# A change to a kernel

A Trainium2 kernel in Tile. Each change is traced through the code before it is run; then its result is given, and at the end why.

## The inputs

From the reference program:

~~~python
D_MODEL = 2048
BATCH = 1
SEQ = 256
DEPTH = 1
DEC_BATCH = 8
DEC_SEQ = 8
PAST_LEN = 2048
PAGE_SIZE = 128
META_TOKENS = 16
D_INNER = 2 * D_MODEL
SSD_HEAD_DIM = 64
SSD_HEADS = D_INNER // SSD_HEAD_DIM
SSD_STATE = 128
SSD_GROUPS = 8
SSD_CONV_W = 4
SSD_CHUNK = 128
SSD_CONV_DIM = D_INNER + 2 * SSD_GROUPS * SSD_STATE
SC_WIDTH = D_MODEL
SC_CONV_W = 3
PROJ_COLS = D_INNER + SSD_CONV_DIM + SSD_HEADS + 4 * SC_WIDTH + 2 * D_MODEL
EPS = 1e-6
kernel_name = "hybrid_ssd_shortconv_gated_decode_step"
_drawn_inputs = setup_inputs
def setup_inputs(seed: int = 0) -> dict:
    key = jax.random.key(seed)
    ks = jax.random.split(key, 24)
    f32 = jnp.float32
    nrm = lambda k, shp, s: jax.random.normal(k, shp, f32) * s
    dt0 = jnp.exp(jax.random.uniform(ks[10], (DEPTH, SSD_HEADS), f32,
                                     np.log(1e-3).astype(np.float32), np.log(1e-1).astype(np.float32)))
    dt_bias = dt0 + jnp.log(-jnp.expm1(-dt0))
    return {
        "x_prompt": nrm(ks[0], (BATCH, SEQ, D_MODEL), 1.0),
        "x_sample": nrm(ks[1], (DEC_BATCH, DEC_SEQ, D_MODEL), 1.0),
        "state_ssd_conv": nrm(ks[2], (DEPTH, DEC_BATCH, SSD_CONV_W - 1, SSD_CONV_DIM), 1.0),
        "state_ssm": nrm(ks[3], (DEPTH, DEC_BATCH, SSD_HEADS, SSD_HEAD_DIM, SSD_STATE), 0.5),
        "state_sconv": nrm(ks[4], (DEPTH, DEC_BATCH, SC_CONV_W - 1, SC_WIDTH), 1.0),
        "meta_tokens": nrm(ks[5], (META_TOKENS, D_MODEL), 1.0),
        "norm_w": 1.0 + nrm(ks[6], (DEPTH, D_MODEL), 0.02),
        "w_in": nrm(ks[7], (DEPTH, D_MODEL, PROJ_COLS), D_MODEL ** -0.5),
        "ssd_conv_w": nrm(ks[8], (DEPTH, SSD_CONV_W, SSD_CONV_DIM), SSD_CONV_W ** -0.5),
        "ssd_conv_b": nrm(ks[9], (DEPTH, SSD_CONV_DIM), 0.02),
        "dt_bias": dt_bias,
        "a_log": jnp.log(jax.random.uniform(ks[11], (DEPTH, SSD_HEADS), f32, 1.0, 16.0)),
        "d_skip": 1.0 + nrm(ks[12], (DEPTH, SSD_HEADS), 0.1),
        "ssd_norm_w": 1.0 + nrm(ks[13], (DEPTH, D_INNER), 0.02),
        "w_ssd_out": nrm(ks[14], (DEPTH, D_INNER, D_MODEL), D_INNER ** -0.5),
        "sconv_w": nrm(ks[15], (DEPTH, SC_CONV_W, SC_WIDTH), SC_CONV_W ** -0.5),
        "w_sconv_out": nrm(ks[16], (DEPTH, SC_WIDTH, D_MODEL), SC_WIDTH ** -0.5),
        "w_o": nrm(ks[17], (DEPTH, D_MODEL, D_MODEL), D_MODEL ** -0.5),
        "final_norm_w": 1.0 + nrm(ks[18], (D_MODEL,), 0.02),
    }
def setup_inputs(seed=0):
    import zlib
    import numpy as np
    out = dict(_drawn_inputs(seed))
    spreads = {}
    factors = {}
    for name, (base, spread) in spreads.items():
        noise = np.random.default_rng([zlib.crc32(name.encode()), seed]).standard_normal(out[name].shape)
        drawn = base * np.exp(spread * noise) if base else spread * noise
        out[name] = __import__('jax').numpy.asarray(drawn.astype(out[name].dtype))
    for name, factor in factors.items():
        out[name] = (out[name] * factor).astype(out[name].dtype)
    return out
~~~

## The kernel

This version passes the check below.

~~~python
from contextlib import ExitStack
import concourse.bass as bass
import concourse.tile as tile
from concourse import mybir
from concourse._compat import with_exitstack
F32 = mybir.dt.float32
F32R = mybir.dt.float32r
AF = mybir.ActivationFunctionType
ALU = mybir.AluOpType
PSUM = bass.MemoryType.PSUM
P = 128
T = 336
META = 16
TV = T - META
DM = 2048
KT = DM // P
NB = 8
NG = 8
NH = 64
HP = 64
EPS = 1e-6
NSTEP = 22
C_ID, C_U, C_M1, C_UQ, C_M1Q, C_ONE = 0, 128, 256, 384, 464, 544
C_SE, C_SY, C_SEG = 672, 800, 880
C_ALL = 888
V_CW, V_CB, V_NW, V_SNW, V_SCW, V_FW, V_D = 0, 192, 240, 256, 288, 336, 352
V_ALL = 384
def fb(ap):
    return ap.bitcast(F32)
def bc(ap, shape):
    return ap.to_broadcast(shape)
@with_exitstack
def tile_hybrid_step(ctx, tc, xT, w1, w2, wdt, wso, wsc, wo, cmask, vec, hvec, convst, sconvst, h0T,
                     yT, convo, ssmp, ssms, sconvo):
    nc = tc.nc
    mult, add, sub = ALU.mult, ALU.add, ALU.subtract
    keep = ctx.enter_context(tc.tile_pool(name="keep", bufs=1))
    wp = ctx.enter_context(tc.tile_pool(name="wp", bufs=3))
    ps = ctx.enter_context(tc.tile_pool(name="ps", bufs=2, space=PSUM))
    dr = ctx.enter_context(tc.tile_pool(name="dr", bufs=1, space=bass.MemoryType.DRAM))
    ac_d = [dr.tile([NH, n], F32, name=f"ac_d{c}") for c, n in enumerate((P, P, 80))]
    mb_d = dr.tile([KT, P, TV], F32, name="mb_d")
    sg_d = dr.tile([KT, P, TV], F32, name="sg_d")
    xq_d = [dr.tile([80, 4, 512], F32, name=f"xq_d{i}") for i in range(2)]
    bq_d = [dr.tile([80, 4, P], F32, name=f"bq_d{i}") for i in range(2)]
    V = keep.tile([P, V_ALL], F32, name="V")
    CR = keep.tile([P, C_ALL], F32R, name="CR")
    HV = keep.tile([NH, 2], F32, name="HV")
    SCS = keep.tile([P, KT, 9, 2], F32, name="SCS")
    ya = keep.tile([P, KT, T], F32, name="ya")
    hhi = keep.tile([P, KT, T], F32R, name="hhi")
    hlo = keep.tile([P, KT, T], F32R, name="hlo")
    CM = fb(CR)
    ident = CM[:, C_ID:C_ID + P]
    ones = CM[:, C_ONE:C_ONE + P]
    m1R, m1qR, onesR = CR[:, C_M1:C_M1 + P], CR[:80, C_M1Q:C_M1Q + 80], CR[:, C_ONE:C_ONE + P]
    uR, uqR = CR[:, C_U:C_U + P], CR[:80, C_UQ:C_UQ + 80]
    U, UQ = CM[:, C_U:C_U + P], CM[:80, C_UQ:C_UQ + 80]
    mhalf = keep.tile([P, 1], F32, name="mhalf")
    nc.vector.memset(mhalf, -0.5)
    def col(base, i):
        return V[:, base + i:base + i + 1]
    def wblk(src, n=1024):
        raw = wp.tile([P, 1024], F32, name="wraw")
        nc.sync.dma_start(raw[:, :n], src)
        hi = wp.tile([P, 1024], F32R, name="whi")
        nc.scalar.activation(hi[:, :n], raw[:, :n], AF.Copy)
        lo = wp.tile([P, 1024], F32R, name="wlo")
        nc.vector.tensor_tensor(lo[:, :n], raw[:, :n], fb(hi[:, :n]), sub)
        return hi, lo
    def mm(out, hi, lo, xh, xl, base, nk, k0, first, last, m=P):
        for k in range(nk):
            w = hi[:, base + k * m:base + k * m + m]
            nc.tensor.matmul(out, w, xh(k0 + k), start=first and k == 0, stop=False)
            nc.tensor.matmul(out, w, xl(k0 + k), start=False, stop=False)
        for k in range(nk):
            w = lo[:, base + k * m:base + k * m + m]
            nc.tensor.matmul(out, w, xh(k0 + k), start=False, stop=last and k == nk - 1)
    def unit(src, xh, xl, n):
        pt = ps.tile([P, 512], F32, name="pj")
        for half in range(2):
            hi, lo = wblk(src[:, half * 1024:half * 1024 + 1024])
            mm(pt[:, :n], hi, lo, xh, xl, 0, 8, half * 8, half == 0, half == 1)
        return pt[:, :n]
    def proj(src, t0):
        return unit(src, lambda k: hhi[:, k, t0:T], lambda k: hlo[:, k, t0:T], T - t0)
    def rstd(pool, sums, t0, inv, eps):
        nt, w = T - t0, T // 3
        spans = [(a, a + w) for a in (0, w, nt - w)]
        pt_ = ps.tile([P, 512], F32, name="ms")
        for c, (a, b) in enumerate(spans):
            for i, sq in enumerate(sums):
                nc.tensor.matmul(pt_[:w, c:c + 1], sq[:, a:b], ones[:, 0:1],
                                 start=i == 0, stop=i == len(sums) - 1)
        m = pool.tile([P, 3], F32, name="rs_m", bufs=1)
        r = pool.tile([P, 3], F32, name="rs_r", bufs=1)
        nc.vector.tensor_scalar(m[:w], pt_[:w, 0:3], inv, eps, mult, add)
        nc.gpsimd.tensor_tensor(r[:w], m[:w], bc(mhalf[:w], [w, 3]), ALU.pow)
        yield
        pb_ = ps.tile([P, 512], F32, name="ms")
        for c, (a, b) in enumerate(spans):
            dg = pool.tile([P, P], F32, name="rs_d", tag="cbm", bufs=2)
            nc.vector.tensor_scalar(dg[:w, :w], ident[:w, :w], r[:w, c:c + 1], None, mult)
            nc.tensor.matmul(pb_[:, a:b], ones[:w, :], dg[:w, :w], start=True, stop=True)
        yield
        return pb_[:, :nt]
    def eights(ap, w=8):
        return ap.rearrange("p (b t) -> p b t", t=w)
    def run(gen):
        while True:
            try:
                next(gen)
            except StopIteration as e:
                return e.value
    act = keep.tile([P, 3, NH], F32, name="act")
    dtt = keep.tile([P, 3, NH], F32, name="dtt")
    tet = keep.tile([P, 3, NH], F32, name="tet")
    eat = keep.tile([P, 3, NH], F32, name="eat")
    eaY = keep.tile([P, NH], F32, name="eaY")
    cdec = keep.tile([P, 2, NH], F32, name="cdec")
    decS = keep.tile([P, NB, NH], F32, name="decS")
    CH = ((0, P), (P, P), (2 * P, 80))
    with tc.tile_pool(name="pa", bufs=2) as pa:
        nc.sync.dma_start(V, vec)
        nc.sync.dma_start(ya[:, 0:2, :], xT[:, 0:2, :])
        wb = [[wblk(w2[16][:, 0:1024])], []]
        nc.sync.dma_start(ya[:, 2:4, :], xT[:, 2:4, :])
        nc.sync.dma_start(ya[:, 4:8, :], xT[:, 4:8, :])
        wb[1].append(wblk(w2[32][:, 0:1024]))
        nc.sync.dma_start(ya[:, 8:12, :], xT[:, 8:12, :])
        wb[0].append(wblk(w2[16][:, 1024:2048]))
        nc.sync.dma_start(ya[:, 12:16, :], xT[:, 12:16, :])
        wb[1].append(wblk(w2[32][:, 1024:2048]))
        nc.gpsimd.tensor_scalar(V[:, V_CW:V_CW + 240], V[:, V_CW:V_CW + 240], 0.5, None, mult)
        nc.gpsimd.tensor_scalar(V[:, V_SCW:V_SCW + 48], V[:, V_SCW:V_SCW + 48], 0.5, None, mult)
        uhi = pa.tile([P, KT, T], F32R, name="uhi", tag="vhi", bufs=1)
        ulo = pa.tile([P, KT, T], F32R, name="ulo", tag="vlo", bufs=1)
        for k in range(KT):
            nc.scalar.activation(uhi[:, k, :], ya[:, k, :], AF.Copy, scale=col(V_NW, k))
            nc.vector.scalar_tensor_tensor(ulo[:, k, :], ya[:, k, :], col(V_NW, k), fb(uhi[:, k, :]), mult, sub)
        pu = [ps.tile([P, 512], F32, name="pj") for _ in range(2)]
        for half in range(2):
            for k in range(8):
                for i in range(2):
                    hi, lo = wb[i][half]
                    kk = 8 * half + k
                    for j, (w, x) in enumerate(((hi, uhi), (hi, ulo), (lo, uhi))):
                        nc.tensor.matmul(pu[i][:, :T - 14], w[:, k * P:k * P + P], x[:, kk, 14:],
                                         start=kk == 0 and j == 0, stop=kk == 15 and j == 2)
        def uproj(src, t0):
            return unit(src, lambda k: uhi[:, k, t0:T], lambda k: ulo[:, k, t0:T], T - t0)
        def conv_in(j, pr, pre=None, fac=None):
            c_s = pa.tile([P, T - 14], F32, name="c_s")
            if fac is None:
                nc.scalar.activation(c_s, pre[0] if pre else pr(w2[16 + j], 14), AF.Copy)
            else:
                nc.vector.tensor_tensor(c_s, pr(w2[16 + j], 14), fac, mult)
            ph = pre[1] if pre else pr(w2[32 + j], 14)
            up = pa.tile([P, 338], F32, name="up")
            ups = eights(up[:, 258:338], 10)
            nc.vector.tensor_tensor(up[:, :258], c_s[:, :258], ph[:, :258], mult)
            nc.vector.tensor_tensor(ups[:, :, 2:10], eights(c_s[:, 258:]), eights(ph[:, 258:]), mult)
            return up, ups
        def conv_out(j, up, ups, z, b):
            nc.gpsimd.tensor_copy(ups[:, :, 0:2], SCS[:, j, 1:9, :])
            nc.gpsimd.tensor_copy(SCS[:, j, 0, :], up[:, 256:258])
            nc.gpsimd.tensor_copy(SCS[:, j, 1:9, :], ups[:, :, 8:10])
            uc = pa.tile([P, 336], F32, name="uc")
            nc.vector.tensor_scalar(uc, up[:, 0:336], col(V_SCW, 3 * j), None, mult)
            nc.vector.scalar_tensor_tensor(uc, up[:, 1:337], col(V_SCW, 3 * j + 1), uc, mult, add)
            nc.vector.scalar_tensor_tensor(uc, up[:, 2:338], col(V_SCW, 3 * j + 2), uc, mult, add)
            z = z()
            th = pa.tile([P, TV], F32, name="thz")
            nc.scalar.activation(th, z, AF.Tanh, scale=0.5)
            nc.vector.scalar_tensor_tensor(th, th, 1.0, z, add, mult)
            nc.vector.tensor_tensor(th, th, b(), mult)
            nc.vector.tensor_tensor(th[:, :256], th[:, :256], uc[:, :256], mult)
            nc.vector.tensor_tensor(eights(th[:, 256:]), eights(th[:, 256:]), eights(uc[:, 256:336], 10)[:, :, 2:10],
                                    mult)
            return th
        up0, ups0 = conv_in(0, None, [p[:, :T - 14] for p in pu])
        sacc = pa.tile([P, T], F32, name="sacc", bufs=1)
        for k in range(KT):
            sq = pa.tile([P, T], F32, name="sq") if k else sacc
            nc.scalar.activation(sq, ya[:, k, :], AF.Square)
            if k:
                nc.vector.tensor_tensor(sacc, sacc, sq, add)
        def consts(a, b):
            craw = wp.tile([P, 1024], F32, name="craw", tag="wraw")
            nc.sync.dma_start(craw[:, :b - a], cmask[:, a:b])
            nc.vector.tensor_copy(CR[:, a:b], craw[:, :b - a])
        consts(0, C_SE)
        rs = run(rstd(pa, [sacc], 0, 1.0 / DM, EPS))
        rsb = pa.tile([P, T], F32, name="rsb", bufs=1)
        nc.scalar.activation(rsb, rs, AF.Copy)
        rs2 = pa.tile([P, T], F32, name="rs2", bufs=1)
        nc.vector.tensor_tensor(rs2, rsb, rs, mult)
        def scaled(w, name, **kw):
            f = pa.tile([P, TV], F32, name=name, **kw)
            nc.vector.tensor_tensor(f, uproj(w, META), rsb[:, META:], mult)
            return f
        zf = [scaled(w2[48], "zf", bufs=1)]
        bf = [scaled(w2[0], "bf", bufs=1)]
        u1 = conv_in(1, uproj, fac=rs2[:, 14:])
        zf.append(scaled(w2[49], "zf1", tag="sq"))
        bf.append(scaled(w2[1], "bf1", tag="sq"))
        nc.sync.dma_start(SCS, sconvst)
        for k in range(KT):
            hf = ya[:, k, :]
            nc.vector.scalar_tensor_tensor(hf, hf, col(V_NW, k), rsb, mult, mult)
            nc.scalar.activation(hhi[:, k, :], hf, AF.Copy)
            nc.vector.tensor_tensor(hlo[:, k, :], hf, fb(hhi[:, k, :]), sub)
        nc.vector.tensor_tensor(up0[:, :258], up0[:, :258], rs2[:, 14:272], mult)
        nc.vector.tensor_tensor(ups0[:, :, 2:10], ups0[:, :, 2:10], eights(rs2[:, 272:]), mult)
        vhi = pa.tile([P, KT, TV], F32R, name="vhi", bufs=1)
        vlo = pa.tile([P, KT, TV], F32R, name="vlo", bufs=1)
        for j in range(KT):
            u = (up0, ups0) if j == 0 else u1 if j == 1 else conv_in(j, proj)
            if j == 3:
                nc.sync.dma_start(HV, hvec)
                consts(C_SE, C_ALL)
            th = conv_out(j, *u, lambda: zf[j] if j < len(zf) else proj(w2[48 + j], META),
                          lambda: bf[j] if j < len(bf) else proj(w2[j], META))
            nc.scalar.activation(vhi[:, j, :], th, AF.Copy)
            nc.vector.tensor_tensor(vlo[:, j, :], th, fb(vhi[:, j, :]), sub)
        nc.sync.dma_start(sconvo, SCS)
        def tables(pt):
            hi, lo = wblk(wdt)
            pd = ps.tile([P, 512], F32, name="pj")
            mm(pd[:NH, :T], hi, lo, lambda k: hhi[:, k, :], lambda k: hlo[:, k, :], 0, 16, 0, True, True, m=NH)
            yield
            x = pt.tile([NH, T], F32, name="x", bufs=1)
            nc.vector.tensor_scalar(x, pd[:NH, :T], HV[:, 0:1], None, add)
            na = pt.tile([NH, 1], F32, name="na", bufs=1)
            nc.scalar.activation(na, HV[:, 1:2], AF.Exp)
            ax = pt.tile([NH, T], F32, name="ax", bufs=1)
            nc.vector.tensor_scalar(ax, x, -1.0, None, mult)
            nc.vector.tensor_tensor(ax, ax, x, ALU.min)
            e = pt.tile([NH, T], F32, name="e", bufs=1)
            nc.scalar.activation(e, ax, AF.Exp)
            d = pt.tile([NH, T], F32, name="d", bufs=1)
            nc.vector.tensor_scalar(d, e, 2.0, None, add)
            nc.vector.reciprocal(d, d)
            s = pt.tile([NH, T], F32, name="s", bufs=1)
            nc.vector.tensor_tensor(s, e, d, mult)
            s2 = pt.tile([NH, T], F32, name="s2", bufs=1)
            nc.vector.tensor_tensor(s2, s, s, mult)
            acc = pt.tile([NH, T], F32, name="acc", bufs=1)
            nc.vector.tensor_scalar(acc, s2, 2.0 / 17.0, None, mult)
            for n in (15, 13, 11, 9, 7, 5, 3):
                nc.vector.scalar_tensor_tensor(acc, acc, 2.0 / n, s2, add, mult)
            nc.vector.scalar_tensor_tensor(acc, acc, 2.0, s, add, mult)
            dt = pt.tile([NH, T], F32, name="dt", bufs=1)
            nc.vector.scalar_tensor_tensor(dt, x, 0.0, acc, ALU.max, add)
            la = pt.tile([NH, T], F32, name="la", bufs=1)
            nc.vector.tensor_scalar(la, dt, na, -1.0, mult, mult)
            lah = pt.tile([P, 3, NH], F32R, name="lah", bufs=1)
            lal = pt.tile([P, 3, NH], F32R, name="lal", bufs=1)
            acT = pt.tile([NH, T], F32, name="acT", bufs=1)
            yield
            yield
            for c, (t0, n) in enumerate(CH):
                pp = ps.tile([P, 512], F32, name="ms")
                nc.tensor.transpose(pp[:n, 0:NH], dt[:, t0:t0 + n], ident[:NH, :NH])
                nc.tensor.transpose(pp[:n, NH:2 * NH], la[:, t0:t0 + n], ident[:NH, :NH])
                nc.vector.tensor_copy(dtt[:n, c, :], pp[:n, 0:NH])
                laf = pt.tile([P, NH], F32, name="laf")
                nc.vector.tensor_copy(laf[:n], pp[:n, NH:2 * NH])
                nc.vector.tensor_copy(lah[:n, c, :], laf[:n])
                nc.vector.tensor_tensor(lal[:n, c, :], laf[:n], fb(lah[:n, c, :]), sub)
                yield
                pe = ps.tile([P, 512], F32, name="ms")
                m1_, u_ = (m1R, uR) if c < 2 else (m1qR, uqR)
                for o, mk in ((0, m1_), (NH, u_)):
                    nc.tensor.matmul(pe[:n, o:o + NH], mk, lah[:n, c, :], start=True, stop=False)
                    nc.tensor.matmul(pe[:n, o:o + NH], mk, lal[:n, c, :], start=False, stop=True)
                nc.scalar.activation(tet[:n, c, :], pe[:n, 0:NH], AF.Exp)
                nc.scalar.activation(eat[:n, c, :], pe[:n, NH:2 * NH], AF.Exp)
                nc.vector.tensor_copy(act[:n, c, :], pe[:n, NH:2 * NH])
                pa_ = ps.tile([P, 512], F32, name="ms")
                nc.tensor.matmul(pa_[:NH, :n], lah[:n, c, :], u_, start=True, stop=False)
                nc.tensor.matmul(pa_[:NH, :n], lal[:n, c, :], u_, start=False, stop=True)
                nc.vector.tensor_copy(acT[:, t0:t0 + n], pa_[:NH, :n])
                nc.sync.dma_start(ac_d[c][:, :n], acT[:, t0:t0 + n])
                if c:
                    r = P if c == 1 else 16
                    pc = ps.tile([P, 512], F32, name="ms")
                    nc.tensor.matmul(pc[:, :NH], onesR[:r, :], lah[:r, c, :], start=True, stop=False)
                    nc.tensor.matmul(pc[:, :NH], onesR[:r, :], lal[:r, c, :], start=False, stop=True)
                    nc.scalar.activation(cdec[:, c - 1, :], pc[:, :NH], AF.Exp)
                yield
            seg = CM[:80, C_SEG:C_SEG + NB].unsqueeze(2)
            pc = ps.tile([P, 512], F32, name="ms")
            for i, l in enumerate((lah, lal)):
                rr = pt.tile([80, NB, NH], F32R, name=f"rr{i}", bufs=1)
                nc.gpsimd.tensor_tensor(rr, bc(seg, [80, NB, NH]),
                                        bc(fb(l[:80, 2, :]).unsqueeze(1), [80, NB, NH]), mult)
                nc.tensor.matmul(pc, onesR[:80, :], rr.rearrange("p b h -> p (b h)"), start=i == 0, stop=i == 1)
            nc.scalar.activation(decS.rearrange("p b h -> p (b h)"), pc, AF.Exp)
            pc = ps.tile([P, 512], F32, name="ms")
            nc.tensor.matmul(pc[:, 0:NH], CM[:80, C_SE:C_SE + P], eat[:80, 2, :], start=True, stop=True)
            nc.vector.tensor_copy(eaY, pc[:, 0:NH])
            yield
        tab = tables(pa)
        for m in range(KT):
            pg = proj(w2[80 + m], META)
            th = pa.tile([P, TV], F32, name="thg", tag="thz")
            nc.scalar.activation(th, pg, AF.Tanh, scale=0.5)
            py = unit(wsc[m], lambda k: vhi[:, k, :], lambda k: vlo[:, k, :], TV)
            nc.vector.scalar_tensor_tensor(th, th, 1.0, py, add, mult)
            nc.sync.dma_start(mb_d[m], th)
            next(tab, None)
        for _ in tab:
            pass
    def hv(ap, g):
        return ap[:, 8 * g:8 * g + 8].unsqueeze(2)
    with tc.tile_pool(name="pb", bufs=2) as pb:
        pads = [pb.tile([P, 363], F32, name=f"pad{i}", bufs=1) for i in range(2)]
        for pd_ in pads:
            nc.vector.memset(pd_[:, 0:3], 0.0)
        npad = [0]
        CZ = pb.tile([P, 256], F32, name="CZ", bufs=1)
        nc.gpsimd.memset(CZ, 0.0)
        czs = CZ.rearrange("p (q w) -> p q w", w=64)
        def conv_tile(src, j, t0, out, cs):
            pp = proj(src, t0)
            pad = pads[npad[0] % 2]
            npad[0] += 1
            smp = pad[:, 275:363].rearrange("p (b t) -> p b t", t=11)
            nc.scalar.activation(pad[:, 3 + t0:275], pp[:, :272 - t0], AF.Copy)
            nc.scalar.activation(smp[:, :, 3:11], pp[:, 272 - t0:].rearrange("p (b t) -> p b t", t=8), AF.Copy)
            nc.gpsimd.tensor_copy(smp[:, :, 0:3], cs[:, 1:9, :])
            nc.gpsimd.tensor_copy(cs[:, 0, :], pad[:, 272:275])
            nc.gpsimd.tensor_copy(cs[:, 1:9, :], smp[:, :, 8:11])
            i0 = META if t0 else 0
            acc = pb.tile([P, 360], F32, name="cacc")
            nc.scalar.activation(acc[:, i0:], pad[:, i0:360], AF.Identity, bias=col(V_CB, j), scale=col(V_CW, 4 * j))
            for k in range(1, 4):
                nc.vector.scalar_tensor_tensor(acc[:, i0:], pad[:, i0 + k:360 + k], col(V_CW, 4 * j + k),
                                               acc[:, i0:], mult, add)
            th = pb.tile([P, 360], F32, name="cth", bufs=1)
            nc.scalar.activation(th[:, i0:], acc[:, i0:], AF.Tanh)
            nc.vector.scalar_tensor_tensor(out[:, i0:272], th[:, i0:272], 1.0, acc[:, i0:272], add, mult)
            nc.vector.scalar_tensor_tensor(
                out[:, 272:].rearrange("p (b t) -> p b t", t=8),
                th[:, 272:360].rearrange("p (b t) -> p b t", t=11)[:, :, 3:11], 1.0,
                acc[:, 272:360].rearrange("p (b t) -> p b t", t=11)[:, :, 3:11], add, mult)
        def conv_units(g, st):
            cs = pb.tile([P, 6, 9, 3], F32, name="cs")
            nc.sync.dma_start(cs, convst[:, g])
            BT = st["BT"] = pb.tile([P, T], F32, name="BT")
            conv_tile(w1[64 + g], 32 + g, 0, BT, cs[:, 4])
            yield
            CT = st["CT"] = pb.tile([P, T], F32, name="CT")
            conv_tile(w1[72 + g], 40 + g, 12, CT, cs[:, 5])
            nc.gpsimd.memset(CT[:, 0:META], 0.0)
            yield
            xs = st["xs"] = pb.tile([P, 4, T], F32, name="xs")
            for t in range(4):
                conv_tile(w1[32 + 4 * g + t], 4 * g + t, 0, xs[:, t, :], cs[:, t])
                yield
            nc.sync.dma_start(convo[:, g], cs)
        def z_units(g, st):
            st["zs"] = []
            for t in range(4):
                pz = proj(w1[4 * g + t], META)
                z = pb.tile([P, TV], F32, name="zs", bufs=4)
                nc.scalar.activation(z, pz, AF.Tanh, scale=0.5)
                nc.vector.scalar_tensor_tensor(z, z, 1.0, pz, add, mult)
                st["zs"].append(z)
                yield
        def big(tag, bufs, dt=F32):
            return pb.tile([P, 512], dt, name=tag, bufs=bufs)
        def split(ap, w=HP):
            return ap.rearrange("p (h e) -> p h e", e=w)
        def ssd(g, st):
            BT, CT, xs = st["BT"], st["CT"], st["xs"]
            for s_ in range(2):
                nc.gpsimd.tensor_copy(czs[:, :, 40 * s_:40 * s_ + 8],
                                      CT[:, 272:336].rearrange("p (q w) -> p q w", w=16)[:, :, 8 * s_:8 * s_ + 8])
            h0, h0t = [], []
            ys = [pb.tile([P, T], F32, name="ys", bufs=4) for _ in range(4)]
            W, xdt, xe, bt, cbm, hst = ([None] * 3 for _ in range(6))
            W[0], W[1] = (pb.tile([P, 8, P], F32, name="W") for _ in range(2))
            W[2] = pb.tile([P, 8, 80], F32, name="W2", bufs=1)
            E = pb.tile([P, 8, P], F32, name="E", bufs=1)
            E2 = pb.tile([P, 8, META], F32, name="E2", bufs=1)
            for c, (t0, n) in enumerate(CH):
                nc.sync.dma_start(W[c], ac_d[c][8 * g:8 * g + 8, :].partition_broadcast(P))
            def rows(c):
                t0, n = CH[c]
                pp = ps.tile([P, 512], F32, name="ms")
                for t in range(4):
                    nc.tensor.transpose(pp[:n, t * P:t * P + P], xs[:, t, t0:t0 + n], ident)
                pq = ps.tile([P, 512], F32, name="ms")
                nc.tensor.transpose(pq[:n, 0:P], BT[:, t0:t0 + n], ident)
                nc.tensor.matmul(pq[:n, P:P + n], BT[:, t0:t0 + n], CT[:, t0:t0 + n], start=True, stop=True)
                xdt[c] = big("xdt", 3)
                nc.vector.tensor_tensor(split(xdt[c][:n]), split(pp[:n]), bc(hv(dtt[:n, c, :], g), [n, 8, HP]), mult)
                bt[c] = pb.tile([P, P], F32, name="bt", bufs=3)
                nc.scalar.activation(bt[c][:n], pq[:n, 0:P], AF.Copy)
                cbm[c] = pb.tile([P, P], F32, name="cbm")
                nc.vector.tensor_tensor(cbm[c][:n, :n], pq[:n, P:P + n], U if c < 2 else UQ, mult)
            def decay(c):
                n, w = CH[c][1], W[c]
                if c == 1:
                    nc.scalar.activation(E, w, AF.Exp)
                if c == 2:
                    nc.scalar.activation(E2, w[:, :, :META], AF.Exp)
                for h in range(8):
                    nc.vector.tensor_scalar(w[:n, h, :n], w[:n, h, :n], act[:n, c, 8 * g + h:8 * g + h + 1], 0.0,
                                            sub, ALU.min)
                nc.scalar.activation(w[:n, :, :n], w[:n, :, :n], AF.Exp)
            def weights(c):
                n, w = CH[c][1], W[c]
                nc.vector.tensor_tensor(w[:n, :, :n], w[:n, :, :n], bc(cbm[c][:n, :n].unsqueeze(1), [n, 8, n]), mult)
                xe[c] = big("xe", 2)
                nc.gpsimd.tensor_tensor(split(xe[c][:n]), split(xdt[c][:n]), bc(hv(tet[:n, c, :], g), [n, 8, HP]), mult)
                if c == 1:
                    nc.gpsimd.tensor_tensor(E, E, bc(CT[:, P:2 * P].unsqueeze(1), [P, 8, P]), mult)
                if c == 2:
                    nc.gpsimd.tensor_tensor(E2, E2, bc(CT[:, 2 * P:272].unsqueeze(1), [P, 8, META]), mult)
            def carry(c):
                hst[c] = hn = big("hst", 2)
                if c:
                    nc.gpsimd.tensor_tensor(split(hn), split(hst[c - 1]), bc(hv(cdec[:, c - 1, :], g), [P, 8, HP]),
                                            mult)
            def state(c, lhs, rhs, tag):
                if tag == "yb":
                    pst = ps.tile([P, 2, 512], F32, name=tag, bufs=1)[:, 0, :]
                else:
                    pst = ps.tile([P, 512], F32, name=tag)
                nc.tensor.matmul(pst, lhs, rhs, start=True, stop=True)
                if c:
                    nc.vector.tensor_tensor(hst[c], hst[c], pst, add)
                else:
                    nc.scalar.activation(hst[c], pst, AF.Copy)
            def shrink(b0, b1):
                for b in range(b0, b1):
                    nc.gpsimd.tensor_tensor(split(h0[b]), split(h0[b]), bc(hv(decS[:, b, :], g), [P, 8, HP]), mult)
            rows(0)
            yield
            decay(0)
            yield
            rows(1)
            for u in range(4):
                h = pb.tile([P, 2, 512], F32, name="h0", bufs=4)
                nc.sync.dma_start(h, h0T[g, :, 2 * u:2 * u + 2, :])
                h0 += [h[:, 0, :], h[:, 1, :]]
                h0t.append(h)
            yield
            weights(0)
            yield
            decay(1)
            yield
            carry(0)
            state(0, bt[0], xe[0], "sg")
            rows(2)
            yield
            carry(1)
            weights(1)
            yield
            decay(2)
            yield
            state(1, bt[1], xe[1], "sg")
            po = ps.tile([P, 512], F32, name="ms")
            for s_ in range(2):
                for q in range(4):
                    nc.tensor.matmul(po[32 * q:32 * q + 32], CZ[:, 64 * q + 32 * s_:64 * q + 32 * s_ + 32],
                                     h0[2 * q + s_], start=s_ == 0, stop=s_ == 1)
            yield
            weights(2)
            yo = big("xe", 2)
            nc.vector.tensor_tensor(split(yo), split(po), bc(hv(eaY, g), [P, 8, HP]), mult)
            shrink(0, 2)
            yield
            carry(2)
            shrink(2, 4)
            yield
            yb = ps.tile([P, 2, 512], F32, name="yb", bufs=1)
            yq = ps.tile([P, 512], F32, name="sg")
            for c, (t0, n) in enumerate(CH):
                y = yb[:, c, :] if c < 2 else yq
                off = [None, (hst[0], E, P), (hst[1], E2, META)][c]
                for t in range(4):
                    lhs = [(xdt[c][:n], W[c][:n, :, :n], n)] + ([off] if c else [])
                    for i, (x, w, m) in enumerate(lhs):
                        for q in range(2):
                            h = 2 * t + q
                            nc.tensor.matmul(y[q * HP:(q + 1) * HP, t * n:t * n + m],
                                             x[:, h * HP:(h + 1) * HP], w[:, h, :], start=t == 0 and i == 0,
                                             stop=t == 3 and i == len(lhs) - 1 and c < 2)
            for t in range(4):
                nc.tensor.matmul(yq[:, t * 80:t * 80 + 80], yo[:, t * P:t * P + P], CM[:, C_SY:C_SY + 80],
                                 start=False, stop=t == 3)
            for t in range(4):
                nc.vector.scalar_tensor_tensor(eights(ys[t][:, :256], P), eights(xs[:, t, :256], P),
                                               col(V_D, 4 * g + t), yb[:, :, t * P:t * P + P], mult, add)
            yield
            xe2 = pb.tile([P, 2, 512], F32R, name="xe2", tag="E", bufs=1)
            nc.scalar.activation(xe2[:80, 0, :], xe[2][:80], AF.Copy)
            bhh = pb.tile([P, 2, P], F32R, name="bhh", bufs=1)
            nc.scalar.activation(bhh[:80, 0, :], bt[2][:80], AF.Copy)
            for t in range(4):
                nc.vector.scalar_tensor_tensor(ys[t][:, 256:], xs[:, t, 256:], col(V_D, 4 * g + t),
                                               yq[:, t * 80:t * 80 + 80], mult, add)
            nc.vector.tensor_tensor(xe2[:80, 1, :], xe[2][:80], fb(xe2[:80, 0, :]), sub)
            nc.vector.tensor_tensor(bhh[:80, 1, :], bt[2][:80], fb(bhh[:80, 0, :]), sub)
            shrink(4, 6)
            yield
            xq, bq = xq_d[g % 2], bq_d[g % 2]
            for r in range(2):
                nc.sync.dma_start(xq[:, 2 * r:2 * r + 2, :], fb(xe2[:80]))
                nc.sync.dma_start(bq[:, r:r + 3:2, :], fb(bhh[:80]))
            zs = st["zs"]
            for t in range(4):
                nc.vector.tensor_tensor(ys[t][:, META:], ys[t][:, META:], zs[t], mult)
                nc.scalar.activation(zs[t], ys[t][:, META:], AF.Square)
            shrink(6, 8)
            yield
            x3 = big("xdt", 3, F32R)
            b3 = pb.tile([P, P], F32R, name="b3", bufs=1)
            xh = pb.tile([P, 2, 512], F32R, name="xh", tag="W")
            bh = pb.tile([P, 2, P], F32R, name="bh", bufs=1)
            for d, q in ((x3, xq), (b3, bq)):
                nc.sync.dma_start(fb(d[:64]), q[:16].rearrange("p r c -> (p r) c"))
            for d, q in ((xh, xq), (bh, bq)):
                for u in range(2):
                    nc.sync.dma_start(fb(d[:, u, :]), q[16 + 32 * u:48 + 32 * u].rearrange("p r c -> (p r) c"))
            for t in range(1, 4):
                nc.gpsimd.tensor_tensor(zs[0], zs[0], zs[t], add)
            yield
            yield
            norm = rstd(pb, [zs[0]], META, 1.0 / 512, 4.0 * EPS)
            next(norm)
            yield
            state(2, b3[:64], x3[:64], "yb")
            nc.sync.dma_start(ssmp[g], hst[2])
            for u in range(2):
                up = [ps.tile([P, 512], F32, name="sg" if b % 2 else "ms") for b in range(4)]
                for b in range(4):
                    q = slice(32 * b, 32 * b + 32)
                    nc.tensor.matmul(up[b], bh[q, u, :], xh[q, u, :], start=True, stop=True)
                for b in range(4):
                    nc.vector.tensor_tensor(h0[4 * u + b], h0[4 * u + b], up[b], add)
                yield
                if u == 0:
                    rs = run(norm)
                for b in range(2):
                    nc.sync.dma_start(ssms[g, :, 4 * u + 2 * b:4 * u + 2 * b + 2, :], h0t[2 * u + b])
                yield
                if u == 0:
                    yh = pb.tile([P, 4, TV], F32R, name="yh", bufs=1)
                    yl = pb.tile([P, 4, TV], F32R, name="yl", bufs=1)
                    for t in range(4):
                        y = ys[t][:, META:]
                        nc.vector.scalar_tensor_tensor(y, y, col(V_SNW, 4 * g + t), rs, mult, mult)
                        nc.scalar.activation(yh[:, t, :], y, AF.Copy)
                        nc.vector.tensor_tensor(yl[:, t, :], y, fb(yh[:, t, :]), sub)
                    yield
            st["y"] = (yh, yl)
            yield
        def out_units(g, st):
            yh, yl = st["y"]
            for mp in range(8):
                hi, lo = wblk(wso[g, mp])
                for i in range(2):
                    m = 2 * mp + i
                    pp = ps.tile([P, 512], F32, name="pj")
                    mm(pp[:, :TV], hi, lo, lambda k: yh[:, k, :], lambda k: yl[:, k, :], 512 * i, 4, 0, True, True)
                    if g == 0:
                        nc.scalar.activation(ya[:, m, :TV], pp[:, :TV], AF.Copy)
                    else:
                        nc.vector.tensor_tensor(ya[:, m, :TV], ya[:, m, :TV], pp[:, :TV], add)
                yield
        def gate_units(m0, m1):
            for m in range(m0, m1):
                pg = proj(w2[64 + m], META)
                if m < KT // 2:
                    th = pb.tile([P, 360], F32, name="cacc")[:, :TV]
                else:
                    th = pb.tile([P, TV], F32, name="zs", bufs=4)
                nc.scalar.activation(th, pg, AF.Tanh, scale=0.5)
                if m < KT // 2:
                    nc.sync.dma_start(sg_d[m], th)
                else:
                    merge(m, th)
                yield
        def merge(m, th):
            mt = pb.tile([P, T], F32, name="ys", bufs=4)[:, :TV]
            nc.sync.dma_start(mt, mb_d[m])
            nc.vector.scalar_tensor_tensor(th, th, 1.0, ya[:, m, :TV], add, mult)
            nc.vector.tensor_tensor(ya[:, m, :TV], th, mt, add)
        def weave(units, steps, lead, n):
            done = 0
            for i, _ in enumerate(units):
                if i < lead:
                    continue
                want = (i + 1 - lead) * NSTEP / max(n - lead, 1)
                while done < want and next(steps, "end") != "end":
                    done += 1
            for _ in steps:
                pass
        from itertools import chain
        S = [{} for _ in range(NG)]
        for _ in conv_units(0, S[0]):
            pass
        for g in range(NG):
            parts = [z_units(g, S[g])]
            n = 4
            if g:
                parts.append(out_units(g - 1, S[g - 1]))
                n += 8
            if g in (0, NG - 1):
                parts.append(gate_units(0, 4) if g == 0 else gate_units(4, 8))
                n += 4
            if g < NG - 1:
                parts.append(conv_units(g + 1, S[g + 1]))
                n += 6
            weave(chain(*parts), ssd(g, S[g]), 0, n)
        for mp, _ in enumerate(out_units(NG - 1, S[NG - 1])):
            if mp < 4:
                for m in (2 * mp, 2 * mp + 1):
                    th = pb.tile([P, TV], F32, name="zs", bufs=4)
                    nc.sync.dma_start(th, sg_d[m])
                    merge(m, th)
        for _ in gate_units(8, KT):
            pass
    with tc.tile_pool(name="pc", bufs=3) as pc_:
        for m in range(KT):
            nc.scalar.activation(hhi[:, m, :TV], ya[:, m, :TV], AF.Copy)
            nc.vector.tensor_tensor(hlo[:, m, :TV], ya[:, m, :TV], fb(hhi[:, m, :TV]), sub)
        sacc = pc_.tile([P, TV], F32, name="sacc", bufs=1)
        for m in range(KT):
            xr = pc_.tile([P, TV], F32, name="xr")
            nc.sync.dma_start(xr, xT[:, m, META:])
            po = unit(wo[m], lambda k: hhi[:, k, :TV], lambda k: hlo[:, k, :TV], TV)
            nc.vector.scalar_tensor_tensor(ya[:, m, :TV], po, 0.5, xr, mult, add)
            sq = pc_.tile([P, TV], F32, name="sqf") if m else sacc
            nc.scalar.activation(sq, ya[:, m, :TV], AF.Square)
            if 0 < m < KT - 1:
                nc.gpsimd.tensor_tensor(sacc, sacc, sq, add)
        rs = run(rstd(pc_, [sacc, sq], META, 1.0 / DM, EPS))
        rsb = pc_.tile([P, TV], F32, name="rsb", bufs=1)
        for q in range(8):
            for m in (2 * q, 2 * q + 1):
                if q % 3 == 2:
                    fx = pc_.tile([P, TV], F32, name="fx", bufs=4)
                    nc.scalar.activation(fx, ya[:, m, :TV], AF.Copy, scale=col(V_FW, m))
                    nc.gpsimd.tensor_tensor(ya[:, m, :TV], fx, rsb, mult)
                else:
                    nc.vector.scalar_tensor_tensor(ya[:, m, :TV], ya[:, m, :TV], col(V_FW, m), rs, mult, mult)
                if q == 0:
                    nc.sync.dma_start(yT[:, m, :], ya[:, m, :TV])
            if q:
                nc.sync.dma_start(yT[:, 2 * q:2 * q + 2, :], ya[:, 2 * q:2 * q + 2, :TV])
            else:
                nc.scalar.activation(rsb, rs, AF.Copy)
def _constants():
    import numpy as np
    c = np.zeros((P, C_ALL), np.float32)
    i = np.arange(P)
    c[:, C_ID:C_ID + P] = np.eye(P)
    c[:, C_U:C_U + P] = i[:, None] <= i[None]
    c[:, C_M1:C_M1 + P] = i[:, None] > i[None]
    q = np.arange(80)
    seg = np.where(q < 16, 0, 1 + (q - 16) // 8)
    same = seg[:, None] == seg[None]
    c[:80, C_UQ:C_UQ + 80] = (q[:, None] <= q[None]) & same
    c[:80, C_M1Q:C_M1Q + 80] = (q[:, None] > q[None]) & same
    c[:, C_ONE:C_ONE + P] = 1
    b, r, t = i // 32, i % 32 // 8, i % 8
    ok = r < 2
    to = (16 + 16 * b + 8 * r + t)[ok]
    c[to, C_SE + i[ok]] = 1
    c[i[ok], C_SY + to] = 1
    for s in range(NB):
        c[16 + 8 * s:24 + 8 * s, C_SEG + s] = 1
    return c
def _conv_order():
    import numpy as np
    g = np.arange(NG)[:, None]
    return np.concatenate([4 * g + np.arange(4), 32 + g, 40 + g], 1)
def _arrays(i):
    import numpy as np
    i = {k: np.asarray(v) for k, v in i.items()}
    f = np.ascontiguousarray
    x = np.concatenate([i["meta_tokens"], i["x_prompt"][0], i["x_sample"].reshape(64, DM)], 0)
    w = i["w_in"][0]
    def ptiles(v):
        return v.reshape(-1, P).T
    def wt(a):
        n = a.shape[1] // P
        return f(a.reshape(a.shape[0] // P, P, n, P).transpose(2, 1, 0, 3)).reshape(n, P, -1)
    vec = np.concatenate([
        i["ssd_conv_w"][0].reshape(4, 48, P).transpose(2, 1, 0).reshape(P, 192),
        ptiles(i["ssd_conv_b"][0]), ptiles(i["norm_w"][0]), ptiles(i["ssd_norm_w"][0]),
        i["sconv_w"][0].reshape(3, KT, P).transpose(2, 1, 0).reshape(P, 48),
        ptiles(i["final_norm_w"]), ptiles(np.repeat(i["d_skip"][0], HP))], 1)
    cst = np.zeros((P, NG, 6, 9, 3), np.float32)
    cst[:, :, :, 1:] = i["state_ssd_conv"][0].reshape(NB, 3, 48, P).transpose(3, 2, 0, 1)[:, _conv_order()]
    sst = np.zeros((P, KT, 9, 2), np.float32)
    sst[:, :, 1:] = i["state_sconv"][0].reshape(NB, 2, KT, P).transpose(3, 2, 0, 1)
    return {
        "xT": f(x.reshape(T, KT, P).transpose(2, 1, 0)),
        "w1": wt(w[:, :10240]),
        "w2": wt(w[:, 10304:]),
        "wdt": f(w[:, 10240:10304].reshape(KT, P, NH).transpose(1, 0, 2)).reshape(P, KT * NH),
        "wso": f(i["w_ssd_out"][0].reshape(8, 4, P, 8, 2, P).transpose(0, 3, 2, 4, 1, 5)).reshape(8, 8, P, 1024),
        "wsc": wt(i["w_sconv_out"][0]),
        "wo": wt(i["w_o"][0]),
        "cmask": _constants(),
        "vec": f(vec),
        "hvec": f(np.stack([i["dt_bias"][0], i["a_log"][0]], 1)),
        "convst": cst,
        "sconvst": sst,
        "h0T": f(i["state_ssm"][0].reshape(NB, NG, 512, P).transpose(1, 3, 0, 2)),
    }
_OUTS = [("yT", (P, KT, TV)), ("convo", (P, NG, 6, 9, 3)), ("ssmp", (NG, P, 512)),
         ("ssms", (NG, P, NB, 512)), ("sconvo", (P, KT, 9, 2))]
def _build(shapes):
    import concourse.bacc as _bacc
    import concourse.tile as _tile
    nc = _bacc.Bacc("TRN2", target_bir_lowering=False, num_devices=1)
    args = [nc.dram_tensor(n, s, F32, kind="ExternalInput").ap() for n, s in shapes]
    args += [nc.dram_tensor(n, s, F32, kind="ExternalOutput").ap() for n, s in _OUTS]
    with _tile.TileContext(nc) as tc:
        tile_hybrid_step(tc, *args)
    return nc
def kernel(**inputs):
    import numpy as np
    from concourse.bass_utils import run_bass_kernel_spmd as _run
    arrays = _arrays(inputs)
    nc = _build([(n, a.shape) for n, a in arrays.items()])
    r = _run(nc, [arrays], core_ids=[0]).results[0]
    f = np.ascontiguousarray
    y = r["yT"].transpose(2, 1, 0).reshape(TV, DM)
    conv = np.empty((9, 3, 48, P), np.float32)
    conv[:, :, _conv_order()] = r["convo"].transpose(3, 4, 1, 2, 0)
    conv = conv.reshape(9, 3, 48 * P)
    sconv = r["sconvo"].transpose(2, 3, 1, 0).reshape(9, 2, DM)
    ssmp = r["ssmp"].transpose(0, 2, 1).reshape(1, 1, NH, HP, P)
    ssms = r["ssms"].transpose(2, 0, 3, 1).reshape(1, NB, NH, HP, P)
    return (f(y[:256])[None], f(y[256:]).reshape(NB, 8, DM),
            f(conv[0])[None, None], f(ssmp), f(sconv[0])[None, None],
            f(conv[1:])[None], f(ssms), f(sconv[1:])[None])
~~~

## The check

Each version is built for the chip and then run in the instruction-level simulator with its race detector on. The run must end, and the outputs must be finite and agree with the reference within bounds. A version can fail by a data race, a semaphore race, a deadlock, NaN or inf, wrong values, a read of memory that it has not written, or a refusal by the build. The simulator fills memory that was never written with NaN and refuses most reads of bytes that still belong to an earlier tile. Tile gives a tile its slot at its first write; tiles of one tag take their slots in the order in which the code first writes them, while other ready work may be reordered; a deadlock over slots is found when the kernel is built.

## Change 1, to the kernel above

~~~diff
--- before.py
+++ after.py
@@ -19,6 +19,7 @@
 NH = 64
 HP = 64
 EPS = 1e-6
+WARM = 8
 NSTEP = 22
 C_ID, C_U, C_M1, C_UQ, C_M1Q, C_ONE = 0, 128, 256, 384, 464, 544
 C_SE, C_SY, C_SEG = 672, 800, 880
@@ -121,40 +122,62 @@
     decS = keep.tile([P, NB, NH], F32, name="decS")
     CH = ((0, P), (P, P), (2 * P, 80))
     with tc.tile_pool(name="pa", bufs=2) as pa:
-        nc.sync.dma_start(V, vec)
-        nc.sync.dma_start(ya[:, 0:2, :], xT[:, 0:2, :])
-        wb = [[wblk(w2[16][:, 0:1024])], []]
-        nc.sync.dma_start(ya[:, 2:4, :], xT[:, 2:4, :])
-        nc.sync.dma_start(ya[:, 4:8, :], xT[:, 4:8, :])
-        wb[1].append(wblk(w2[32][:, 0:1024]))
-        nc.sync.dma_start(ya[:, 8:12, :], xT[:, 8:12, :])
-        wb[0].append(wblk(w2[16][:, 1024:2048]))
-        nc.sync.dma_start(ya[:, 12:16, :], xT[:, 12:16, :])
-        wb[1].append(wblk(w2[32][:, 1024:2048]))
-        nc.gpsimd.tensor_scalar(V[:, V_CW:V_CW + 240], V[:, V_CW:V_CW + 240], 0.5, None, mult)
-        nc.gpsimd.tensor_scalar(V[:, V_SCW:V_SCW + 48], V[:, V_SCW:V_SCW + 48], 0.5, None, mult)
+        warm = pa.tile([P, 256], F32, name="warm", bufs=1)
+        nc.vector.memset(warm, 0.0)
+        nc.scalar.activation(warm[:, 0:1], warm[:, 1:2], AF.Copy)
+        pw = ps.tile([P, 512], F32, name="ms")
+        for _ in range(WARM):
+            nc.tensor.matmul(pw[:, :P], warm[:, P:], warm[:, :P], start=True, stop=True)
         uhi = pa.tile([P, KT, T], F32R, name="uhi", tag="vhi", bufs=1)
         ulo = pa.tile([P, KT, T], F32R, name="ulo", tag="vlo", bufs=1)
+        first = [(w2[16], 14), (w2[32], 14), (w2[48], META)]
+        wb = [tuple(wp.tile([P, 1024], d, name=n) for n, d in (("wraw", F32), ("whi", F32R), ("wlo", F32R)))
+              for _ in first]
+        pu = [ps.tile([P, 512], F32, name=n) for n in ("pj", "pj", "ms")]
+        def lw(a, b):
+            for (src, _), (raw, hi, lo) in zip(first, wb):
+                o = slice(a % 1024, a % 1024 + b - a)
+                nc.sync.dma_start(raw[:, o], src[:, a:b])
+        def lx(a, b):
+            nc.sync.dma_start(ya[:, a:b, :], xT[:, a:b, :])
+        def wsplit(a, b):
+            for raw, hi, lo in wb:
+                o = slice(a % 1024, a % 1024 + b - a)
+                nc.scalar.activation(hi[:, o], raw[:, o], AF.Copy)
+                nc.vector.tensor_tensor(lo[:, o], raw[:, o], fb(hi[:, o]), sub)
+        nc.sync.dma_start(V[:, V_NW:V_NW + KT], vec[:, V_NW:V_NW + KT])
+        lx(0, 1)
+        lw(0, 256)
+        lx(1, 2)
+        lw(256, 512)
+        lx(2, 4)
+        lw(512, 1024)
+        lx(4, 6)
+        lx(6, 8)
+        edge = {0: (0, 256), 2: (256, 512), 4: (512, 1024), 8: (1024, 1536), 12: (1536, 2048)}
         for k in range(KT):
             nc.scalar.activation(uhi[:, k, :], ya[:, k, :], AF.Copy, scale=col(V_NW, k))
             nc.vector.scalar_tensor_tensor(ulo[:, k, :], ya[:, k, :], col(V_NW, k), fb(uhi[:, k, :]), mult, sub)
-        pu = [ps.tile([P, 512], F32, name="pj") for _ in range(2)]
-        for half in range(2):
-            for k in range(8):
-                for i in range(2):
-                    hi, lo = wb[i][half]
-                    kk = 8 * half + k
-                    for j, (w, x) in enumerate(((hi, uhi), (hi, ulo), (lo, uhi))):
-                        nc.tensor.matmul(pu[i][:, :T - 14], w[:, k * P:k * P + P], x[:, kk, 14:],
-                                         start=kk == 0 and j == 0, stop=kk == 15 and j == 2)
+            if k in edge:
+                wsplit(*edge[k])
+            if k in (4, 8):
+                lx(k + 4, k + 6)
+                lw(*edge[k + 4])
+                lx(k + 6, k + 8)
+            for (_, t0), p, (raw, hi, lo) in zip(first, pu, wb):
+                for j, (w, x) in enumerate(((hi, uhi), (hi, ulo), (lo, uhi))):
+                    o = k % 8 * P
+                    nc.tensor.matmul(p[:, :T - t0], w[:, o:o + P], x[:, k, t0:],
+                                     start=k == 0 and j == 0, stop=k == 15 and j == 2)
+        nc.sync.dma_start(V[:, 0:V_NW], vec[:, 0:V_NW])
+        nc.sync.dma_start(V[:, V_NW + KT:], vec[:, V_NW + KT:])
+        nc.gpsimd.tensor_scalar(V[:, V_CW:V_NW], V[:, V_CW:V_NW], 0.5, None, mult)
+        nc.gpsimd.tensor_scalar(V[:, V_SCW:V_SCW + 48], V[:, V_SCW:V_SCW + 48], 0.5, None, mult)
         def uproj(src, t0):
             return unit(src, lambda k: uhi[:, k, t0:T], lambda k: ulo[:, k, t0:T], T - t0)
-        def conv_in(j, pr, pre=None, fac=None):
+        def conv_in(j, pr, pre=None):
             c_s = pa.tile([P, T - 14], F32, name="c_s")
-            if fac is None:
-                nc.scalar.activation(c_s, pre[0] if pre else pr(w2[16 + j], 14), AF.Copy)
-            else:
-                nc.vector.tensor_tensor(c_s, pr(w2[16 + j], 14), fac, mult)
+            nc.scalar.activation(c_s, pre[0] if pre else pr(w2[16 + j], 14), AF.Copy)
             ph = pre[1] if pre else pr(w2[32 + j], 14)
             up = pa.tile([P, 338], F32, name="up")
             ups = eights(up[:, 258:338], 10)
@@ -178,30 +201,36 @@
             nc.vector.tensor_tensor(eights(th[:, 256:]), eights(th[:, 256:]), eights(uc[:, 256:336], 10)[:, :, 2:10],
                                     mult)
             return th
-        up0, ups0 = conv_in(0, None, [p[:, :T - 14] for p in pu])
+        up0, ups0 = conv_in(0, None, [p[:, :T - 14] for p in pu[:2]])
         sacc = pa.tile([P, T], F32, name="sacc", bufs=1)
         for k in range(KT):
             sq = pa.tile([P, T], F32, name="sq") if k else sacc
             nc.scalar.activation(sq, ya[:, k, :], AF.Square)
             if k:
-                nc.vector.tensor_tensor(sacc, sacc, sq, add)
+                nc.gpsimd.tensor_tensor(sacc, sacc, sq, add)
         def consts(a, b):
             craw = wp.tile([P, 1024], F32, name="craw", tag="wraw")
             nc.sync.dma_start(craw[:, :b - a], cmask[:, a:b])
             nc.vector.tensor_copy(CR[:, a:b], craw[:, :b - a])
         consts(0, C_SE)
-        rs = run(rstd(pa, [sacc], 0, 1.0 / DM, EPS))
+        zf = [pa.tile([P, TV], F32, name="zf", bufs=1)]
+        nc.scalar.activation(zf[0], pu[2][:, :TV], AF.Copy)
+        bf = [pa.tile([P, TV], F32, name="bf", bufs=1)]
+        nc.scalar.activation(bf[0], uproj(w2[0], META), AF.Copy)
+        norm = rstd(pa, [sacc], 0, 1.0 / DM, EPS)
+        next(norm)
+        up1, ups1 = conv_in(1, uproj)
+        rs = run(norm)
         rsb = pa.tile([P, T], F32, name="rsb", bufs=1)
         nc.scalar.activation(rsb, rs, AF.Copy)
         rs2 = pa.tile([P, T], F32, name="rs2", bufs=1)
         nc.vector.tensor_tensor(rs2, rsb, rs, mult)
+        for f in (zf[0], bf[0]):
+            nc.vector.tensor_tensor(f, f, rsb[:, META:], mult)
         def scaled(w, name, **kw):
             f = pa.tile([P, TV], F32, name=name, **kw)
             nc.vector.tensor_tensor(f, uproj(w, META), rsb[:, META:], mult)
             return f
-        zf = [scaled(w2[48], "zf", bufs=1)]
-        bf = [scaled(w2[0], "bf", bufs=1)]
-        u1 = conv_in(1, uproj, fac=rs2[:, 14:])
         zf.append(scaled(w2[49], "zf1", tag="sq"))
         bf.append(scaled(w2[1], "bf1", tag="sq"))
         nc.sync.dma_start(SCS, sconvst)
@@ -209,13 +238,14 @@
             hf = ya[:, k, :]
             nc.vector.scalar_tensor_tensor(hf, hf, col(V_NW, k), rsb, mult, mult)
             nc.scalar.activation(hhi[:, k, :], hf, AF.Copy)
-            nc.vector.tensor_tensor(hlo[:, k, :], hf, fb(hhi[:, k, :]), sub)
-        nc.vector.tensor_tensor(up0[:, :258], up0[:, :258], rs2[:, 14:272], mult)
-        nc.vector.tensor_tensor(ups0[:, :, 2:10], ups0[:, :, 2:10], eights(rs2[:, 272:]), mult)
+            (nc.gpsimd if k % 3 == 2 else nc.vector).tensor_tensor(hlo[:, k, :], hf, fb(hhi[:, k, :]), sub)
+        for u_, us in ((up0, ups0), (up1, ups1)):
+            nc.vector.tensor_tensor(u_[:, :258], u_[:, :258], rs2[:, 14:272], mult)
+            nc.vector.tensor_tensor(us[:, :, 2:10], us[:, :, 2:10], eights(rs2[:, 272:]), mult)
         vhi = pa.tile([P, KT, TV], F32R, name="vhi", bufs=1)
         vlo = pa.tile([P, KT, TV], F32R, name="vlo", bufs=1)
         for j in range(KT):
-            u = (up0, ups0) if j == 0 else u1 if j == 1 else conv_in(j, proj)
+            u = (up0, ups0) if j == 0 else (up1, ups1) if j == 1 else conv_in(j, proj)
             if j == 3:
                 nc.sync.dma_start(HV, hvec)
                 consts(C_SE, C_ALL)
~~~

### Trace

**Step 1. The hunks.**
- Constants: `WARM = 8` is added.
- Opening of `pa`: a new tile `warm` ([128, 256] F32, one buffer) and a tile `pw` (tag `ms`). Three `wraw`/`whi`/`wlo` triples come straight from `wp`. `pu` becomes three banks (`pj`, `pj`, `ms`). The loads of `V`, `xT` and the weights are cut up, and one loop over `k` mixes splits, loads and matmuls.
- `conv_in`: `fac` is dropped.
- After it: `pu[:2]`, the `sacc` adds move to GpSimd, `zf[0]` is read from `pu[2]`, `bf[0]` is copied unscaled, and `rstd` is driven in two parts around `conv_in(1, uproj)`.
- End: a third of the `hlo` subtractions move to GpSimd, and `up1`/`ups1` are scaled with `up0`/`ups0`.

**Step 2. Warm-up operands.** `nc.vector.memset(warm, 0.0)` fills all 256 columns before ScalarE reads column 1 and writes column 0. The matmuls take `warm[:, P:]` and `warm[:, :P]`, both written, and put 128 fp32 columns in one bank. Each has `start=True`, so stale bits do not matter. Nothing reads `pw`, so its last accessor is the eighth matmul and its slot can then go free. Both operands are SBUF fp32, as in the `ones` matmuls of `rstd`.

**Step 3. PSUM slots.** Tags are `pj` 2, `ms` 2, `sg` 2 and `yb` 2 banks, eight in all, with no new tag. The `ms` writes in order are `pw` (slot 0), `pu[2]` (slot 1), `pt_` in `rstd`, then `pb_`. `pt_` needs `pw` or `pu[2]` gone, and `pw` depends only on warm-up matmuls. `pb_` needs `pt_` or `pu[2]` gone; the reader of `pu[2]`, `nc.scalar.activation(zf[0], pu[2][:, :TV], AF.Copy)`, precedes it in the code and waits only on the `k` loop. In `pj`, `pu[0]` and `pu[1]` are read by `conv_in(0, ...)` before `uproj(w2[0], META)` needs a third. No slot waits on a later instruction.

**Step 4. Do three open groups disturb each other?** The Trainium skill's PSUM page says a `first_mm` clears its whole bank over the quadrants written. Here the groups for `w2[16]`, `w2[32]` and `w2[48]` sit in three separate banks. `start=k == 0 and j == 0` fires once for each, and `stop` at k = 15, j = 2. Widths are 322, 322 and 320 columns, below 512.

**Step 5. Weight halves, by hand.** Could a block be overwritten while still needed?
- k = 0: `wsplit(0, 256)` fills `hi[0:256]`; the matmuls take columns 0:128, and at k = 1 128:256.
- k = 2: `wsplit(256, 512)` serves k = 2, 3.
- k = 4: `wsplit(512, 1024)` serves k = 4..7. Then `lw(1024, 1536)` gives `slice(0, 512)` and overwrites `raw[0:512]`, whose readers were issued at k = 0 and 2. Tile orders that write after those reads.
- k = 8: `wsplit(1024, 1536)` rewrites `hi[0:512]`, last read by matmuls k = 0..3, again an ordered write after read. Matmul k = 8 uses `o = 0`. Then `lw(1536, 2048)` writes `raw[512:1024]`, whose reader was the k = 4 split.
- k = 12: `wsplit(1536, 2048)` fills `hi[512:1024]`, and k = 12..15 use `o` = 512..896.

Every block is the one its k needs.

**Step 6. Activations.** The preamble loads blocks 0, 1, 2:4, 4:6, 6:8. At k = 4 come 8:10 and 10:12, at k = 8 12:14 and 14:16. All sixteen arrive, each issued before its `uhi`. The SP queue stalls at `lw(1024, 1536)` for splits fed by loads issued ahead of it, so these waits form no loop.

**Step 7. Slots in `wp`.** The three triples hold all nine slots. `raw` is first written in order 0, 1, 2 by `lw`, `hi` and `lo` in order by `wsplit`. The fourth `wraw` is `craw`, which needs triple 0's `raw` after the k = 12 split; the next `whi`/`wlo` need the k = 15 matmuls. None of these depends on a later tile.

**Step 8. Pieces of `V`.** `V_NW` is 240, so the first load gives 240:256, all that `col(V_NW, k)` reads. The two later loads cover 0:240 and 256:384, and together the three cover 384. The halving covers 0:240 and 288:336 once each, after its loads and before `conv_out` reads `V_SCW`.

**Step 9. The split `rstd`.** `next(norm)` runs the column sums and the power, then stops at the first `yield`. `ones` and `ident` come from `consts(0, C_SE)`, which precedes it. `run(norm)` passes the second `yield` and returns `pb_[:, :336]`. `rs2` then has one PSUM input, as the VectorE rule requires.

**Step 10. Scale factors.** `zf[0]` is the raw product and `f * rsb[:, META:]` scales it over 320 columns; likewise `bf[0]`. Earlier `up1` carried `rs2` through `c_s`; now the product is multiplied once by `rs2[:, 14:272]` (258 columns) and `eights(rs2[:, 272:])` (64). The scaling precedes `conv_out(1)`, which copies the tails into `SCS`. No factor is lost or doubled.

**Step 11. Two live `up` tiles.** `up` has two buffers, now holding `up0` and `up1`. The third appears in `conv_in(2, proj)`, after `conv_out(0)` and `conv_out(1)`. Columns 0:2 of each `ups` are written in `conv_out` before `uc` reads them. `zf1` and `bf1` still occupy the two `sq` slots, and no later `sq` follows.

**Step 12. GpSimd operands.** `sacc`, `sq`, `ya`, `hhi` and `hlo` are all SBUF. The F32R output of a GpSimd `tensor_tensor` has a working example in `rr`, and fp32 subtraction is ordinary elementwise work. Each `hlo[:, k, :]` waits on `hhi[:, k, :]` through tile dependencies. The change of `ya` in place follows the squares and `ulo`; `uproj` reads `uhi`, not `ya`.

**Step 13. Space and names.** Growth is 1024 bytes per partition for `warm`. `keep` is about 76.7 kB, `wp` 36.9 kB and `pa` about 84.6 kB, roughly 198.2 kB against 213 kB. `first` in `mm`, and `t0` in the nested functions that use it, are shadowed by parameters or locals; `fac` has no caller left.

**Step 14. Weighing.** No fault was found. The riskiest access is the reuse of `raw` and `hi` halves inside live tiles; `o = k % 8 * P` together with the `edge` table closes it, since each rewrite follows its last readers in code and Tile orders it. The remaining doubt is an unread `pw` or an unseen builder rule. The forecast is a pass.

Verdict before the run: it passes the check (chance of passing: 88 in 100).

### Result

The version passed the check. It also gave the right result on a Trainium2 chip.

## Why change 1 passed

A near version read memory that it had not written, or went out of bounds:

~~~text
RuntimeError: Attempt to read data for sbuf tensor ya_79 (id: 10) accessed memory that's uninitialized
~~~

From that version to this one:

~~~diff
--- before.py
+++ after.py
@@ -160,8 +160,9 @@
             nc.vector.scalar_tensor_tensor(ulo[:, k, :], ya[:, k, :], col(V_NW, k), fb(uhi[:, k, :]), mult, sub)
             if k in edge:
-                if k >= 8:
-                    lw(*edge[k])
-                    lx(k, k + 4)
                 wsplit(*edge[k])
+            if k in (4, 8):
+                lx(k + 4, k + 6)
+                lw(*edge[k + 4])
+                lx(k + 6, k + 8)
             for (_, t0), p, (raw, hi, lo) in zip(first, pu, wb):
                 for j, (w, x) in enumerate(((hi, uhi), (hi, ulo), (lo, uhi))):
~~~

Tile orders accesses by the code, so the rule, from the code, is that each load of `ya` must stand before its first reader. The place most easily broken is the `k` loop: `nc.scalar.activation(uhi[:, k, :], ya[:, k, :], ...)` heads each trip, while half of `ya` is loaded from inside that loop.

The preamble covers blocks 0 to 7. At k = 4, `lx(k + 4, k + 6)` and `lx(k + 6, k + 8)` bring 8:10 and 10:12; at k = 8 they bring 12:14 and 14:16. Blocks 8 and 12 are thus requested four trips before they are read.

The near version issued `lx(k, k + 4)` under `if k >= 8`, below the activation and the `ulo` operation of the same trip. At k = 8 both read `ya[:, 8, :]` with no load before them in the code, and at k = 12 block 12 likewise. The message names `ya_79` as uninitialized but not the reader; the activation at k = 8 is the likely one. Its `lw(*edge[k])` stood above `wsplit(*edge[k])`, so the weights were not at fault.

The passing version also issues `lw(*edge[k + 4])` four trips early into a `raw` half already split: columns 0:512 after k = 0 and 2, columns 512:1024 after k = 4.

The trace in hindsight. The forecast was right. Step 6 decided it: "All sixteen arrive, each issued before its `uhi`", with the ranges counted correctly; this is exactly the property the near version lacked. Step 14 ranks the `raw` and `hi` reuse as riskiest, while the near version broke on `ya`, which step 6 had closed. The pass settles step 14's doubt over an unread `pw` and a builder rule, and the chip result was right as well.

To carry over. When loads move from ahead of a loop into it, list for each trip the blocks already requested and check that every load stands above the first line that reads its block, the trip's opening lines included.
